# A change to a kernel

A Trainium2 kernel in raw Bass. Each change is traced through the code before it is run; then its result is given, and at the end why.

## The inputs

From the reference program:

~~~python
D_MODEL = 1024
BATCH = 1
SEQ = 256
DEPTH = 1
D_MIX = D_MODEL
CONV_WIDTH = D_MIX // 2
CONV_GROUPS = 8
CONV_K = 3
GLA_WIDTH = D_MIX - CONV_WIDTH
GLA_HEADS = 4
GLA_DV = GLA_WIDTH // GLA_HEADS
GLA_DK = GLA_DV // 2
GLA_RANK = 16
GLA_NORMALIZER = 16.0
GLA_CHUNK = 64
N_EXPERTS = 32
TOP_K = 4
D_FF = D_MODEL
SWIGLU_LIMIT = 7.0
SWIGLU_ALPHA = 1.702
MOE_BLOCK = 256
RMS_EPS = 1e-5
D_IN = 3 * CONV_WIDTH + 2 * GLA_HEADS * GLA_DK + 2 * GLA_WIDTH + GLA_RANK
kernel_name = "hybrid_conv_gla_moe_block"
_drawn_inputs = setup_inputs
def setup_inputs(seed: int = 0) -> dict:
    key = jax.random.key(seed)
    ks = jax.random.split(key, 17)
    f32 = jnp.float32
    def nrm(k, shape, scale):
        return jax.random.normal(k, shape, f32) * scale
    return {
        "x": nrm(ks[0], (BATCH, SEQ, D_MODEL), 1.0),
        "norm_mix_g": 1.0 + nrm(ks[1], (DEPTH, D_MODEL), 0.02),
        "w_in": nrm(ks[2], (DEPTH, D_MODEL, D_IN), D_MODEL ** -0.5),
        "conv_w": nrm(ks[3], (DEPTH, CONV_K, CONV_WIDTH), CONV_K ** -0.5),
        "w_gk_up": nrm(ks[4], (DEPTH, GLA_RANK, GLA_HEADS * GLA_DK), GLA_RANK ** -0.5),
        "b_gk_up": nrm(ks[5], (DEPTH, GLA_HEADS * GLA_DK), 0.1),
        "gla_norm_g": 1.0 + nrm(ks[6], (DEPTH, GLA_DV), 0.02),
        "w_out": nrm(ks[7], (DEPTH, D_MIX, D_MODEL), D_MIX ** -0.5),
        "norm_ffn_g": 1.0 + nrm(ks[8], (DEPTH, D_MODEL), 0.02),
        "w_router": nrm(ks[9], (DEPTH, D_MODEL, N_EXPERTS), D_MODEL ** -0.5),
        "b_router": nrm(ks[10], (DEPTH, N_EXPERTS), 0.01),
        "w_gate_up": nrm(ks[11], (DEPTH, N_EXPERTS, D_MODEL, 2 * D_FF), D_MODEL ** -0.5),
        "b_gate_up": nrm(ks[12], (DEPTH, N_EXPERTS, 2 * D_FF), 0.02),
        "w_down": nrm(ks[13], (DEPTH, N_EXPERTS, D_FF, D_MODEL), D_FF ** -0.5),
        "b_down": nrm(ks[14], (DEPTH, N_EXPERTS, D_MODEL), 0.02),
        "norm_final_g": 1.0 + nrm(ks[15], (D_MODEL,), 0.02),
    }
def setup_inputs(seed=0):
    import zlib
    import numpy as np
    out = dict(_drawn_inputs(seed))
    spreads = {}
    factors = {'gla_norm_g': 3.248,
     'b_router': 2.917,
     'b_gate_up': 6.225,
     'b_down': 7.204,
     'norm_final_g': 2.868}
    for name, (base, spread) in spreads.items():
        noise = np.random.default_rng([zlib.crc32(name.encode()), seed]).standard_normal(out[name].shape)
        drawn = base * np.exp(spread * noise) if base else spread * noise
        out[name] = jnp.asarray(drawn.astype(out[name].dtype))
    for name, factor in factors.items():
        out[name] = (out[name] * factor).astype(out[name].dtype)
    return out
~~~

## The kernel

This version passes the check below. Parts that the changes do not touch are left out, as marked.

~~~python
import numpy as np
import concourse.bass as bass
from concourse import mybir
from contextlib import ExitStack
P = 128
D = 1024
T = 256
TT = T // P
KT = D // P
CONV = 512
CT = CONV // P
TAPS = 3
HEADS = 4
DK = 64
DV = 128
PAIRS = HEADS // 2
CH = 64
NCH = T // CH
RANK = 16
QUAD = 32
# ... lines 21 to 33 left out
COL_BGK, COL_GLA, COL_CONV, COL_FFN = 0, 2, 3, 3 + TAPS * CT
NCOLS = COL_FFN + KT
FIRST_KS = ((0, 1), (1, 2), (2, 4), (4, KT))
GPAD = 64
CHUNK = 4096
SLOT_BYTES = 4 * CHUNK
RING = 12
BIG = 3.0e38
# ... lines 42 to 47 stand in the diff
ORDER = (FREE, 2, 3, 4, 5, 6, 7, 8, 9, 0, 1, 10)
IN_PARTS = {10: 2, 12: 4, 13: 2, 14: 2, 15: 2, 16: 2, 17: 2}
QUARTER = 256
BY_K = CHUNK // KT
# ... lines 52 to 60 left out
def mix_slot(m):
    return m % MIX_SLOTS
# ... lines 63 to 66 left out
LOAD_ORDER = load_order()
# ... lines 68 to 77 left out
        self.first, self.odd = first, odd
# ... lines 79 to 90 left out
    for g, (it, j) in enumerate(LOAD_ORDER):
# ... lines 92 to 106 left out
def build(nc, x, x_cols, cols_in, w_qk, w_in, w_gk_down, w_gk_up, w_out, w_router, b_router, w_expert, b_gate_up, w_down_last, b_down, norm_final_g, out):
# ... lines 108 to 117 left out
    with ctx:
        def sem(name):
            return ctx.enter_context(nc.semaphore(name))
        def at(name, shape, offset, dt=f32):
            return nc.alloc_sbuf_tensor_at(name, shape, dt, offset=LOW + offset)
        def row(names, offset, limit):
            made = []
            for name, shape, dt in names:
                made.append(at(name, shape, offset, dt))
                offset += -(-4 * int(np.prod(shape[1:])) // 32) * 32
            assert offset <= limit, (names[0][0], offset, limit)
            return made
        def slot_at(i):
            return KEPT + ORDER.index(i) * SLOT_BYTES
# ... lines 132 to 136 left out
        y_t = at("y_t", [P, KT, T], 8192)
# ... lines 138 to 160 left out
        table_f = at("table_f", [1, 2 * TABLE], table_at)
        br_bc, lg, left, ex = row((
            ("br_bc", [P, E], f32), ("lg", [P, TT, E], f32), ("left", [P, TT, E], f32),
            ("ex", [P, TT, E], f32)), 18432, 20480)
        gk, la, lb, e_neg, e_rem, k_rem, reset, wgk, gkl = row((
            ("gk", [P, PAIRS, T], f32), ("la", [P, PAIRS, T], f32), ("lb", [P, PAIRS, T], f32),
# ... lines 167 to 178 stand in the diff
        g_t, sil, conv, u_t = row((
            ("g_t", [P, HEADS, T], f32), ("sil", [P, HEADS, T], f32), ("conv", [P, CT, T], f32),
            ("u_t", [P, CT, T], f32)), slot_at(9), slot_end(9))
        junk = at("junk", [P, D], slot_at(9))
        diag = at("diag", [P, TT, P], slot_at(9) + 2 * 4096)
        g_h, u_pad, wr, wr_g, bc, parts_sb, ident4 = row((
# ... lines 185 to 188 left out
        h_t = g_h[:, GPAD:GPAD + KT * T].rearrange("p (k t) -> p k t", k=KT)
# ... lines 190 to 201 left out
        bank = [ctx.enter_context(nc.psum_tensor(f"bank{i}", [P, 512], f32)) for i in range(4)]
# ... lines 203 to 209 left out
        s_small = sem("small_loaded")
# ... lines 211 to 213 left out
        s_slot = [sem(f"slot{i}_loaded") for i in range(RING)]
# ... lines 215 to 218 left out
        s_v0 = sem("v_weights_first_half_loaded")
# ... lines 220 to 232 left out
        s_pj = sem("projected")
        s_pk = sem("v_kept")
        s_pkd = sem("projection_scaled")
# ... lines 236 to 241 stand in the diff
        s_cs = sem("log_sums_ready")
        s_ex = sem("decays_ready")
        s_dec = sem("decayed_ready")
        s_kt = sem("k_transposed")
        s_krow = sem("k_row_ready")
        s_kv = sem("kv_ready")
        s_st = sem("state_ready")
        s_sc = sem("scores_ready")
        s_sck = sem("scores_kept")
        s_mask = sem("scores_masked")
        s_o = sem("o_ready")
# ... lines 253 to 261 stand in the diff
        s_partk = sem("partial_logits_kept")
        s_id4 = sem("stacked_identity_ready")
        s_lg = sem("logits_ready")
# ... lines 265 to 311 left out
        s_fin = sem("out_ready_dve")
        s_fin1 = sem("out_ready_act")
        s_slot1x = sem("slot_table_ready")
# ... lines 315 to 328 stand in the diff
        @block.sync
        def _(sp):
            for i, (k0, k1) in enumerate(FIRST_KS):
                c = slice(GPAD + k0 * T if i else 0, GPAD + k1 * T)
                src = x_cols[P * c.start:P * c.stop].rearrange("(p n) -> p n", p=P)
                sp.dma_start(g_h[:, c], src).then_inc(s_xc[i], 16)
            sp.dma_start(wgk[:, :, :], w_gk_down.rearrange("p (k r) -> p k r", k=KT)).then_inc(s_small, 16)
            sp.dma_start(wgu[:, :, :], w_gk_up.rearrange("r (a p) -> r a p", p=P)).then_inc(s_small, 16)
            for t in range(TT):
                sp.dma_start(xs[:, t, :], x_v[:, t, :]).then_inc(s_x[t], 16)
            for c in range(1, MIX_CHUNKS):
                if c == MIX_SLOTS:
                    sp.dma_start(ring[FREE][:, :], w_expert[0, 0][:, 0:CHUNK]).then_inc(s_slot[FREE], 16)
                if c >= MIX_SLOTS:
                    sp.wait_ge(s_pj, PROJ.index((c - MIX_SLOTS, 1)) + 1)
                src = w_in[c - 1] if c < WO else w_out[c - WO]
                if c == VV:
                    h = slice(0, CHUNK // 2)
                    sp.dma_start(ring[mix_slot(VV)][:, h], src[:, h]).then_inc(s_v0, 16)
                    h = slice(CHUNK // 2, CHUNK)
                    sp.dma_start(ring[mix_slot(VV)][:, h], src[:, h]).then_inc(s_slot[mix_slot(VV)], 16)
                    continue
                sp.dma_start(ring[mix_slot(c)][:, :], src).then_inc(s_slot[mix_slot(c)], 16)
            def load(it, j, e, c=slice(0, CHUNK)):
                at_c = slice(j % 2 * CHUNK + c.start, j % 2 * CHUNK + c.stop)
                if isinstance(e, int):
                    src = w_expert[e, j // 2][:, at_c]
                else:
                    src = w_expert[ds(e, 1), j // 2, :, at_c].rearrange("e p n -> p (e n)")
                sp.dma_start(ring[expert_slot(it, j)][:, c], src).then_inc(s_slot[expert_slot(it, j)], 16)
            def load_loop():
                with sp.Fori(LOOP_FROM, LOOP_TO, 2) as first:
                    for odd in range(2):
                        for i in range(ITEM_CHUNKS // 2):
                            sp.wait_ge(s_used, first * ITEM_CHUNKS + (odd * ITEM_CHUNKS + 2 * i + 1 - RING + 1))
# ... lines 364 to 381 stand in the diff
                        sp.wait_ge(s_ygla, 2)
                    elif g == 7:
# ... lines 384 to 390 stand in the diff
                        sp.wait_ge(s_op, 4)
                    elif g == 11:
                        sp.wait_ge(s_lg, 2)
                    elif g not in IN_PARTS:
                        sp.wait_ge(s_used, g - RING + 1)
                    if g in IN_PARTS:
                        parts = IN_PARTS[g]
# ... lines 398 to 408 left out
                    elif (it, j) in PIECES:
                        ends = PIECES[it, j]
                        for p in range(len(ends) - 1):
                            c = slice(ends[p], ends[p + 1])
                            at_c = slice(j % 2 * CHUNK + ends[p], j % 2 * CHUNK + ends[p + 1])
                            src = w_down_last[j - 4][:, c] if (it, j // 4) == (E - 1, 1) else w_expert[it, j // 2][:, at_c]
                            sp.dma_start(ring[expert_slot(it, j)][:, c], src).then_inc(s_piece[it, j][p], 16)
# ... lines 416 to 440 left out
            def link(ins):
                steps[0] += 1
                ins.then_inc(s_pool, 1)
                pool.wait_ge(s_pool, steps[0])
# ... lines 445 to 485 left out
        def _(act_e):
            act_e.preload_act_table_set("natural_log_exp_and_others")
            for i, (k0, k1) in enumerate(FIRST_KS):
                c = slice(k0 * HALF, k1 * HALF)
                src = w_qk[P * c.start:P * c.stop].rearrange("(p n) -> p n", p=P)
                act_e.dma_start(ring[mix_slot(QK)][:, c], src).then_inc(s_qk[i], 16)
            act_e.dma_start(cols[:, :], cols_in).then_inc(s_cols, 16)
# ... lines 493 to 496 left out
            def rsqrt(t, total, plus):
                roots[0] += 1
                c = slice(t, t + 1)
                act_e.activation(lnv[:, c], total, ACT.Ln, scale=1.0 / D, bias=plus).then_inc(s_lv, 1)
                act_e.wait_ge(s_lv, roots[0])
                act_e.activation(root[:, c], lnv[:, c], ACT.Exp, scale=-0.5).then_inc(s_rs, 1)
# ... lines 503 to 515 left out
            def keep_v(n):
                i = PROJ[n][1]
                act_e.wait_ge(s_pj, n + 1)
                act_e.activation(v_row[:, i, :], bank[n % 4][:, :], ACT.Copy, scale=rstd[:, i:i + 1]).then_inc(s_pk, 1)
            act_e.wait_ge(s_gkb, 1)
            act_e.activation(la[:, :, :], gk[:, :, :], ACT.Abs).then_inc(s_sp, 1)
            act_e.wait_ge(s_sp, 1)
            act_e.activation(lb[:, :, :], la[:, :, :], ACT.Exp, scale=-1.0).then_inc(s_sp, 1)
            act_e.wait_ge(s_sp, 2)
            act_e.activation(la[:, :, :], lb[:, :, :], ACT.Ln, bias=one_c[:, 0:1]).then_inc(s_ln, 1)
            keep_v(3)
            act_e.wait_ge(s_cs, 1)
            act_e.activation(e_pos[:, :, :], lb[:, :, :], ACT.Exp, scale=1.0 / NORMALIZER).then_inc(s_ex, 1)
# ... lines 529 to 540 stand in the diff
                act_e.activation(o, bank[5 + i][:, :].rearrange("p (a t) -> p a t", a=2), ACT.Ln,
# ... lines 542 to 547 stand in the diff
                act_e.copy(h_t[:, k0:k1, t * P:(t + 1) * P],
                           dst_bank[:, c0:c0 + (k1 - k0) * P].rearrange("p (a t) -> p a t", t=P)).then_inc(s_trA, 1)
            def square_part(i, c0, c1, junk):
                act_e.wait_ge(s_x2, 2 + i + 1)
# ... lines 552 to 559 left out
            act_e.copy(parts_sb[:, :], bank[4][:, P:2 * P]).then_inc(s_partk, 1)
# ... lines 561 to 569 left out
            act_e.activation(ex[:, :, :], ex[:, :, :], ACT.Exp).then_inc(s_le, 1)
            for f in range(2):
                act_e.wait_ge(s_xg, 1)
                act_e.copy(x_row[:, f * 256:(f + 1) * 256], bank[3][:, f * 256:(f + 1) * 256]).then_inc((s_xr_a, s_xr)[f], 1)
            act_e.preload_act_table_set("sigmoid_and_others")
            def keep_gathered(it):
                act_e.wait_ge(s_xg, it + 1)
                act_e.copy(x_row[:, :], bank[3][:, :]).then_inc(s_xr, 1)
            def keep_p_t(it):
                act_e.wait_ge(s_pt, it + 1)
                act_e.copy(p_t_of(it)[:, :], bank[3][:, 0:T]).then_inc(s_ptk, 1)
            def keep_gate_up(it, h):
                act_e.wait_ge(s_used, used_after(it, 2 * h + 1))
                act_e.copy(gu_sb[:, h, :], bank[h][:, :]).then_inc(s_guk, 1)
            def sigmoid(it, h):
                act_e.wait_ge(s_gl, it * 2 + (h + 1))
                act_e.activation(act_of(it)[:, 4 * h:4 * h + 4, :], gu_b[:, 0, :, :], ACT.Sigmoid, scale=ALPHA).then_inc(s_sig, 1)
            def keep_z(it):
                act_e.wait_ge(s_dn, it + 1)
                act_e.copy(z[:, :], bank[0][:, :]).then_inc(s_z, 1)
# ... lines 590 to 652 left out
            def scale(t, c0, c1):
                act_e.activation(y_out[:, t, c0:c1], y_out[:, t, c0:c1], ACT.Copy, scale=rstd[:, t:t + 1]).then_inc(s_fin1, 1)
# ... lines 655 to 661 left out
        def _(dve):
            steps = [0]
            def link(ins):
                steps[0] += 1
                ins.then_inc(s_dve, 1)
                dve.wait_ge(s_dve, steps[0])
            made = [0]
            def rstd_of(t, total, plus):
                c = slice(t, t + 1)
                dve.tensor_scalar(var[:, c], total, -0.5 / D, plus, ALU.mult, ALU.add).then_inc(s_rstd, 1)
# ... lines 672 to 676 left out
                dve.scalar_tensor_tensor(out=rstd[:, c], in0=tmp2[:, c], scalar=1.5, in1=root[:, c],
                                         op0=ALU.add, op1=ALU.mult).then_inc(s_rstd, 1)
                dve.wait_ge(s_rstd, made[0] + 3)
                made[0] += 3
            for i, (k0, k1) in enumerate(FIRST_KS):
                dve.wait_ge(s_xc[i], 16)
                for k in range(k0, k1):
                    dve.tensor_scalar(h_t[:, k, :], h_t[:, k, :], g_mix[:, k:k + 1], None, ALU.mult).then_inc(s_h, 1)
# ... lines 685 to 691 left out
            dve.tensor_copy(bc[:, :], bank[7][:, 0:T]).then_inc(s_bck, 1)
            dve.wait_ge(s_bck, 1)
            def twice(row):
                return row[:, :].rearrange("p (a t) -> p a t", a=1).broadcast_to([P, 2, T])
            def keep_scaled(n):
                what, i = PROJ[n]
                dve.wait_ge(s_pj, n + 1)
# ... lines 699 to 711 stand in the diff
            ins.then_inc(s_gkb, 1)
            dve.wait_ge(s_const, 2)
            dve.wait_ge(s_ln, 1)
            link(dve.scalar_tensor_tensor(out=lb[:, :, :], in0=gk[:, :, :], scalar=0.0, in1=la[:, :, :],
                                          op0=ALU.min, op1=ALU.subtract))
# ... lines 717 to 723 left out
            dve.tensor_tensor(gk_c, lb_c[:, :, CH - 1:CH].broadcast_to([P, PAIRS * NCH, CH]), lb_c,
                              ALU.subtract).then_inc(s_cs, 1)
            dve.wait_ge(s_pkd, 3)
            dve.wait_ge(s_ex, 1)
            dve.scalar_tensor_tensor(out=q_dec[:, :, :], in0=qk[:, 0, :, :], scalar=DK ** -0.5, in1=e_pos[:, :, :],
                                     op0=ALU.mult, op1=ALU.mult).then_inc(s_dec, 1)
            dve.wait_ge(s_ex, 2)
# ... lines 731 to 739 stand in the diff
                for c in range(2):
                    r = slice(CH * c, CH * (c + 1))
                    dve.tensor_copy(sc[r, :, b:HEADS:2, r], src[r, :, :, r]).then_inc(s_sck, 1)
            for n in range(NCH - 1):
                dve.wait_ge(s_kv, n + 1)
                kv = bank[(6, 7, 4)[n]][:, :].rearrange("p (a b v) -> p a b v", a=PAIRS, b=2)
                for b in range(2):
# ... lines 747 to 749 left out
                    else:
                        for a in range(PAIRS):
                            last = (n + 1) * CH - 1
                            ins = dve.scalar_tensor_tensor(out=state[r, n, a, b, :], in0=state[r, n - 1, a, b, :],
                                                           scalar=e_pos[r, a, last:last + 1], in1=kv[r, a, b, :],
                                                           op0=ALU.mult, op1=ALU.add)
                ins.then_inc(s_st, 1)
# ... lines 757 to 775 stand in the diff
                        src = u_pad[:, c, j:j + T]
                        if j == 0:
                            ins = dve.tensor_scalar(conv[:, c, :], src, w, None, ALU.mult)
                        else:
# ... lines 780 to 786 stand in the diff
                link(dve.tensor_tensor(o_r[:, r, :], bank[(7, 4)[i]][:, :].rearrange("p (a t) -> p a t", a=2),
# ... lines 788 to 797 stand in the diff
                              ALU.mult).then_inc(s_wr, 1)
            dve.tensor_reduce(ident4[:, :], ident[:, :].rearrange("p (c e) -> p e c", c=SPLITS), AX.X, ALU.add).then_inc(s_id4, 1)
            def add_out(n, t, c0, c1, src):
                dve.wait_ge(s_op, n + 1)
                dve.tensor_tensor(xs[:, t, c0:c1], xs[:, t, c0:c1], src, ALU.add).then_inc(s_x2, 1)
# ... lines 803 to 833 left out
            dve.tensor_copy(h_t[:, 6:8, P:T], bank[6][:, 2 * P:4 * P].rearrange("p (a t) -> p a t", a=2)).then_inc(s_trD, 1)
# ... lines 835 to 845 left out
            dve.tensor_tensor(gates[:, :, :], ex[:, :, :],
                              ngt[:, :].rearrange("p (t a) -> p t a", a=1).broadcast_to([P, TT, E]), ALU.mult).then_inc(s_gtk, 1)
# ... lines 848 to 857 left out
            def keep_turned(it):
                dve.wait_ge(s_xT, it + 1)
                g = cols[:, COL_FFN:COL_FFN + KT].rearrange("p (a f s) -> p a f s", a=2, s=1)
                dve.tensor_tensor(x_t_of(it)[:, :, :].rearrange("p (a f) s -> p a f s", a=2),
                                  bank[3][:, :].rearrange("p (f a s) -> p a f s", f=4, a=2),
                                  g.broadcast_to([P, 2, 4, SLOTS]), ALU.mult).then_inc(s_xt, 1)
# ... lines 864 to 941 left out
            def times_g(h, t, done):
                def part(x):
# ... lines 944 to 976 left out
            def mean_square(t):
                c = slice(t, t + 1)
                dve.wait_ge(s_sq, 3 + t)
                dve.tensor_scalar(var[:, c], ssh[:, 1, c], 1.0 / D, tmp2[:, c], ALU.mult, ALU.add).then_inc(s_tot, 1)
# ... lines 981 to 992 left out
        def _(pe):
            mm = nc.tensor.matmul
            pe.wait_ge(s_ones, 1)
# ... lines 996 to 1045 stand in the diff
                    pe.wait_ge(s_h, k + 1)
                    for m in ms:
                        ins = mm(bank[m // 2][:, m % 2 * T:(m % 2 + 1) * T], w[:, k, m * P:(m + 1) * P], h_t[:, k, :],
                                 start=k == 0 and m % 2 == 0, stop=k == KT - 1, skip_group_check=True)
                return ins
            for i, (k0, k1) in enumerate(FIRST_KS):
                pe.wait_ge(s_qk[i], 16)
                if k1 < KT:
                    project_qk(range(4), range(k0, k1))
# ... lines 1055 to 1080 stand in the diff
                for b in range(2):
                    h = 2 * a + b
                    ins = mm(bank[(6, 7, 4)[n]][DK * b:DK * (b + 1), h * DV:(h + 1) * DV],
                             k_row[r, n // 2, a * P + b * DK:a * P + (b + 1) * DK],
# ... lines 1085 to 1092 left out
            for b in range(2):
                if b == 1:
                    pe.wait_ge(s_st, 1)
                r = slice(DK * b, DK * (b + 1))
                for a in range(PAIRS):
                    for t in range(TT):
                        for c in range(2):
                            c0 = (a * TT + t) * P + c * CH
                            tokens = slice(t * P + c * CH, t * P + (c + 1) * CH)
# ... lines 1102 to 1109 stand in the diff
                    for t in range(TT):
                        h = 2 * a + b
                        c0 = a * T + t * P
                        mm(bank[(7, 4)[b]][:, c0:c0 + P], v_row[:, t, h * DV:(h + 1) * DV], sc[:, t, h, :],
                           start=a == 0 and t == 0, stop=False, skip_group_check=True)
            for a in range(PAIRS):
                for n in range(1, NCH):
                    for b in range(2):
                        r = slice(DK * b, DK * (b + 1))
                        c0 = a * T + n * CH
                        ins = mm(bank[(7, 4)[b]][:, c0:c0 + CH], state[r, n - 1, a, b, :], q_dec[r, a, n * CH:(n + 1) * CH],
# ... lines 1121 to 1134 stand in the diff
                    mm(bank[1][:, 0:P], ones[:, :], before[:, :], start=True, stop=True)
            def out_project(t, n, q, js, last):
                w = ring[mix_slot(WO + n)][:, :].rearrange("p (q k c) -> p q k c", q=2, k=KT)[:, q, :, :]
                if (t, n, q) == (0, 1, 0):
                    pe.wait_ge(s_slot[mix_slot(WO + 1)], 16 * 2)
                ks = list(range(CT, KT)) + list(range(CT))
# ... lines 1141 to 1147 stand in the diff
                             start=j == 0, stop=j == KT - 1)
                if last:
                    ins.then_inc(s_op, 1)
            def transpose_x(t, k0, k1, ready):
# ... lines 1152 to 1169 left out
            def sum_parts():
                pe.wait_ge(s_partk, 1)
                mm(bank[4][:, 0:E], parts_sb[:, :], ident4[:, :], start=True, stop=True).then_inc(s_lg, 1)
# ... lines 1173 to 1199 left out
            mm(bank[5][:, 0:E], before[:, :], chosen[:, 0, :], start=True, stop=True).then_inc(s_rk, 1)
# ... lines 1201 to 1321 left out
            def scatter(it):
                pe.wait_ge(s_z, number(it) + 1)
                first = isinstance(it, int) and it == 0
# ... lines 1325 to 1462 left out
def _lay_out(inputs):
# ... lines 1464 to 1467 left out
    qk = w[:, :, col0[QK]:col0[QK] + 512].reshape(P, CHUNK)
# ... lines 1469 to 1471 left out
    first = [np.concatenate([g_mix, columns[:, 0:FIRST_KS[0][1] * T]], axis=1)]
# ... lines 1473 to 1484 left out
    last = np.asarray(inputs["w_down"])[0, E - 1].reshape(KT, P, 2, 2, QUARTER)
# ... lines 1486 to 1508 left out
~~~

## The check

Each version is built for the chip and then run in the instruction-level simulator with its race detector on. The run must end, and the outputs must be finite and agree with the reference within bounds. A version can fail by a data race, a semaphore race, a deadlock, NaN or inf, wrong values, a read of memory that it has not written, or a refusal by the build. The simulator fills memory that was never written with NaN and refuses most reads of bytes that still belong to an earlier tile. The race detector takes semaphore waits and drains, with what follows from them, as order. Queue order serves between TensorE's matmuls and transposes, except in the row-tile case below; on another engine it does not order a compute instruction's write after an earlier compute instruction's read, whatever the distance. It also counts as data races, when nothing orders them, two engines on one PSUM bank and 32-partition quadrant, reads included; two matmuls from different row tiles of one tiling mode into one bank and quadrant; and two Pool instructions in which different Q7 cores both read or both write the same 16 partitions, the cores being counted from each operand's start partition. A wait on an engine's compute instruction covers its earlier compute instructions. Most reads of SBUF or PSUM bytes last written under another tensor's name are refused, padding included.

## Change 1, to the kernel above

~~~diff
--- before.py
+++ after.py
@@ -42,6 +42,8 @@
 MIX_CHUNKS = 8
 MIX_SLOTS = 6
 QK, VV, GG, UU, CC, BB, WO = range(7)
+BLOCKED = (GG, UU, CC, BB)
+PRODUCTS, SUMS, PARTS, QUADS = 7, 4, 4, 4
 ITEM_CHUNKS = 6
 HALF = 512
 FREE = 11
@@ -167,12 +169,15 @@
             ("e_neg", [P, PAIRS, T], f32), ("e_rem", [P, PAIRS, T], f32), ("k_rem", [P, PAIRS, T], f32),
             ("reset", [P, PAIRS * NCH, CH], f32), ("wgk", [P, KT, QUAD], f32), ("gkl", [P, T], f32)),
             slot_at(6), slot_end(6))
-        qk, k_dec, q_dec, e_pos, k_row, wgu, bc2 = row((
+        qk, k_dec, q_dec, e_pos, k_row, wgu = row((
             ("qk", [P, 2, PAIRS, T], f32), ("k_dec", [P, PAIRS, 2, T], f32), ("q_dec", [P, PAIRS, T], f32),
-            ("e_pos", [P, PAIRS, T], f32), ("k_row", [P, TT, PAIRS * P], f32), ("wgu", [P, PAIRS, P], f32), ("bc2", [P, T], f32)),
+            ("e_pos", [P, PAIRS, T], f32), ("k_row", [P, TT, PAIRS * P], f32), ("wgu", [P, PAIRS, P], f32)),
             slot_at(7), slot_end(7))
         o_r = qk[:, :, :, :].rearrange("p a b t -> p (a b) t")
         o_sq = k_dec[:, :, :, :].rearrange("p a b t -> p (a b) t")
+        h_sums = at("h_sums", [P, 4, 4, P], slot_at(6))
+        parts_of = at("parts_of", [P, PARTS, 2, P], slot_at(6) + 8192)
+        w_sum = at("w_sum", [P, 4, 2 * P], slot_at(6) + 12288)
         v_row, state, sc = row((
             ("v_row", [P, TT, HEADS * DV], f32), ("state", [P, NCH - 1, PAIRS, 2, DV], f32),
             ("sc", [P, TT, HEADS, P], f32)), slot_at(8), slot_end(8))
@@ -236,6 +241,12 @@
         s_diag = sem("rstd_diagonal_ready")
         s_bc = sem("rstd_spread")
         s_bck = sem("rstd_spread_kept")
+        s_prod = sem("block_product_ready")
+        s_sum = sem("weight_sum_ready")
+        s_hs = sem("h_half_scaled")
+        s_ts = sem("h_sum_ready")
+        s_part = sem("block_product_kept")
+        s_quad = sem("quadrant_ready")
         s_gk = sem("gk_ready")
         s_gkb = sem("gk_biased")
         s_ln = sem("softplus_ready")
@@ -253,9 +264,9 @@
         s_osq = sem("o_squared")
         s_ms = sem("o_mean_ready")
         s_or = sem("o_rsqrt_ready")
-        s_sg = sem("silu_exp_ready")
+        s_sg = sem("sigmoid_of_g_ready")
+        s_sil = sem("silu_ready")
         s_ygla = sem("y_gla_ready")
-        s_yconv = sem("y_conv_ready")
         s_op = sem("out_projected")
         s_x2 = sem("x2_ready")
         s_parts = sem("partial_logits_ready")
@@ -315,14 +326,20 @@
         s_out = sem("out_stored")
         s_dve = sem("dve_step")
         s_pool = sem("pool_step")
-        PROJ = [(QK, 0), (QK, 1), ("gk", 0), (VV, 0), (VV, 1), (GG, 0), (GG, 1),
-                (UU, 0), (UU, 1), (CC, 0), (CC, 1), (BB, 0), (BB, 1)]
+        PROJ = [(QK, 0), (QK, 1), ("gk", 0), (VV, 0), (VV, 1)]
         OUT_BANK = (5, 6, 1, 2, 7)
         TURN_BANK = ((0, 3), (0, 6))
         def two_tiles(n):
             return bank[n % 4][:, :].rearrange("p (a t) -> p a t", a=2)
         def chunk_view(c, k):
             return ring[mix_slot(c)][:, :].rearrange("p (k n) -> p k n", k=k)
+        def w_block(c, m, half):
+            return chunk_view(BLOCKED[c], KT)[:, 4 * half:4 * half + 4, 2 * P * m:2 * P * (m + 1)]
+        def h_block(half, t):
+            return h_t[:, 4 * half:4 * half + 4, t * P:(t + 1) * P]
+        def quad_of(x, m, t):
+            return x[:, 2 * m:2 * m + 2, t * P:(t + 1) * P]
+        acc_a, acc_b, acc_c, acc_d = (bank[i][:, 0:2 * P].rearrange("p (a t) -> p a t", a=2) for i in (1, 2, 3, 0))
         def weights(it, j):
             return ring[expert_slot(it, j)][:, :].rearrange("p (k a n) -> p k a n", k=4, a=2)
         block = ctx.enter_context(nc.Block())
@@ -364,18 +381,17 @@
                             sp.dma_start(ring_pair[odd * ITEM_CHUNKS // 2 + i][:, :],
                                          w_expert[ds(first + odd, 1), i].rearrange("e p n -> p (e n)")).then_inc(
                                              s_slot[signal_slot(InLoop(first, odd), 2 * i)], 16)
-            for g, (it, j) in enumerate(LOAD_ORDER):
+            for g in [0, 1, 2, 7, 3, 4, 5, 6] + list(range(8, len(LOAD_ORDER))):
+                it, j = LOAD_ORDER[g]
                 if it in PAIRED:
                     if g == LOOP_FROM * ITEM_CHUNKS:
                         load_loop()
                     continue
                 if g > 0:
                     if g < 5:
-                        sp.wait_ge(s_pj, PROJ.index((g + 1, 1)) + 1)
+                        sp.wait_ge(s_prod, PRODUCTS * g)
                     elif g == 5:
-                        sp.wait_ge(s_dec, 3)
-                        sp.wait_ge(s_ex, 3)
-                        sp.wait_ge(s_kt, 1)
+                        sp.wait_ge(s_quad, QUADS * len(BLOCKED))
                     elif g == 6:
                         sp.wait_ge(s_o, 2)
                         sp.wait_ge(s_ms, 2)
@@ -384,7 +400,7 @@
                         sp.wait_ge(s_o, 2)
                     elif g == 8:
                         sp.wait_ge(s_ygla, 2)
-                        sp.wait_ge(s_yconv, 2)
+                        sp.wait_ge(s_quad, QUADS * len(BLOCKED))
                     elif g == 9:
                         sp.wait_ge(s_op, 3)
                     elif g == 10:
@@ -529,12 +545,26 @@
             act_e.activation(e_neg[:, :, :], lb[:, :, :], ACT.Exp, scale=-1.0 / NORMALIZER).then_inc(s_ex, 1)
             act_e.activation(e_rem[:, :, :], gk[:, :, :], ACT.Exp, scale=1.0 / NORMALIZER).then_inc(s_ex, 1)
             keep_v(4)
-            act_e.wait_ge(s_pkd, 5)
-            act_e.activation(sil[:, :, :], g_t[:, :, :], ACT.Exp, scale=-1.0).then_inc(s_sg, 1)
+            def keep_part(c, p, product, src):
+                act_e.wait_ge(s_prod, PRODUCTS * c + product)
+                act_e.copy(parts_of[:, p, :, :], src).then_inc(s_part, 1)
+            def keep_parts(c):
+                act_e.wait_ge(s_quad, QUADS * c)
+                keep_part(c, 0, 1, acc_a)
+                keep_part(c, 1, 3, acc_c)
+                keep_part(c, 2, 4, acc_d)
+                keep_part(c, 3, 5, acc_a)
+            keep_parts(0)
+            act_e.preload_act_table_set("sigmoid_and_others")
+            act_e.wait_ge(s_quad, QUADS)
+            act_e.activation(sil[:, :, :], g_t[:, :, :], ACT.Sigmoid).then_inc(s_sg, 1)
+            act_e.preload_act_table_set("natural_log_exp_and_others")
+            keep_parts(1)
             for i in range(2):
                 act_e.wait_ge(s_o, i + 1)
                 act_e.activation(o_sq[:, 2 * i:2 * i + 2, :], bank[(7, 4)[i]][:, :].rearrange("p (a t) -> p a t", a=2),
                                  ACT.Square).then_inc(s_osq, 1)
+            keep_parts(2)
             for i in range(2):
                 act_e.wait_ge(s_ms, i + 1)
                 o = o_r[:, 2 * i:2 * i + 2, :]
@@ -542,6 +572,7 @@
                                  scale=1.0 / DV, bias=eps_c[:, 0:1]).then_inc(s_ol, 1)
                 act_e.wait_ge(s_ol, i + 1)
                 act_e.activation(o, o, ACT.Exp, scale=-0.5).then_inc(s_or, 1)
+            keep_parts(3)
             def keep_x2(n, t, k0, k1, dst_bank):
                 act_e.wait_ge(s_tr, n + 1)
                 c0 = k0 % 4 * P
@@ -699,13 +730,50 @@
                 if what == "gk":
                     dve.tensor_tensor(gkl[:, :], bank[n % 4][:, 0:T], bc[:, :], ALU.mult).then_inc(s_pkd, 1)
                     return
-                if what == UU:
-                    dve.wait_ge(s_bck, 2)
-                dst = qk[:, i, :, :] if what == QK else {GG: g_t, UU: u_t}[what][:, 2 * i:2 * i + 2, :]
-                dve.tensor_tensor(dst, two_tiles(n), twice(bc2 if what == UU else bc), ALU.mult).then_inc(s_pkd, 1)
+                dve.tensor_tensor(qk[:, i, :, :], two_tiles(n), twice(bc), ALU.mult).then_inc(s_pkd, 1)
+            def scale_h(t):
+                dve.wait_ge(s_pj, PROJ.index((VV, t)) + 1)
+                c = slice(t * P, (t + 1) * P)
+                dve.tensor_tensor(h_t[:, :, c], h_t[:, :, c], bc[:, c].rearrange("p (k t) -> p k t", k=1).broadcast_to([P, KT, P]),
+                                  ALU.mult).then_inc(s_hs, 1)
+            def sum_1(c):
+                dve.wait_ge(s_slot[mix_slot(BLOCKED[c])], 16)
+                if c > 0:
+                    dve.wait_ge(s_prod, PRODUCTS * (c - 1) + 3)
+                dve.tensor_tensor(w_sum[:, :, :], w_block(c, 1, 0), w_block(c, 1, 1), ALU.add).then_inc(s_sum, 1)
+            def sum_3(c):
+                dve.tensor_tensor(w_block(c, 1, 0), w_block(c, 0, 0), w_block(c, 1, 0), ALU.subtract).then_inc(s_sum, 1)
+            def sum_2(c):
+                dve.wait_ge(s_sum, SUMS * c + 1)
+                dve.wait_ge(s_prod, PRODUCTS * c + 1)
+                dve.tensor_tensor(w_block(c, 0, 0), w_sum[:, :, :], w_block(c, 0, 0), ALU.subtract).then_inc(s_sum, 1)
+            def sum_4(c):
+                dve.wait_ge(s_sum, SUMS * c + 3)
+                dve.wait_ge(s_prod, PRODUCTS * c + 2)
+                dve.tensor_tensor(w_block(c, 0, 1), w_block(c, 0, 1), w_block(c, 0, 0), ALU.subtract).then_inc(s_sum, 1)
+            def quadrant(c, m, t, product, src, part):
+                dst = quad_of((g_t, u_t, u_pad[:, :, TAPS - 1:], y_t)[c], m, t)
+                dve.wait_ge(s_prod, PRODUCTS * c + product)
+                ins = dve.tensor_tensor(dst, src, parts_of[:, part, :, :], ALU.add)
+                if BLOCKED[c] in (CC, BB):
+                    link(ins)
+                    ins = dve.tensor_tensor(dst, dst, quad_of(u_t if BLOCKED[c] == CC else conv, m, t), ALU.mult)
+                ins.then_inc(s_quad, 1)
+            def quad_11(c):
+                dve.wait_ge(s_part, PARTS * c + 1)
+                quadrant(c, 0, 0, 2, acc_b, 0)
+            def quad_22(c):
+                dve.wait_ge(s_part, PARTS * c + 3)
+                link(dve.tensor_tensor(parts_of[:, 1, :, :], parts_of[:, 1, :, :], parts_of[:, 2, :, :], ALU.add))
+                dve.wait_ge(s_part, PARTS * c + 4)
+                quadrant(c, 1, 1, 5, parts_of[:, 3, :, :], 1)
+            def quad_21(c):
+                dve.wait_ge(s_part, PARTS * c + 4)
+                quadrant(c, 1, 0, 6, acc_d, 3)
+            def quad_12(c):
+                quadrant(c, 0, 1, 7, acc_c, 3)
             for n in (2, 0, 1):
                 keep_scaled(n)
-            dve.tensor_tensor(bc2[:, :], bc[:, :], bc[:, :], ALU.mult).then_inc(s_bck, 1)
             dve.wait_ge(s_gk, 1)
             for a in range(PAIRS):
                 ins = dve.tensor_scalar(gk[:, a, :], bank[4][:, a * T:(a + 1) * T], cols[:, a:a + 1], None, ALU.add)
@@ -731,9 +799,27 @@
             dve.tensor_tensor(k_dec[:, :, 0, :], qk[:, 1, :, :], e_neg[:, :, :], ALU.mult).then_inc(s_dec, 1)
             dve.wait_ge(s_ex, 3)
             dve.tensor_tensor(k_rem[:, :, :], qk[:, 1, :, :], e_rem[:, :, :], ALU.mult).then_inc(s_dec, 1)
+            scale_h(0)
+            sum_1(0)
+            sum_3(0)
+            scale_h(1)
+            dve.wait_ge(s_hs, 2)
+            dve.tensor_tensor(h_sums[:, 0, :, :], h_block(0, 1), h_block(0, 0), ALU.subtract).then_inc(s_ts, 1)
+            dve.tensor_tensor(h_sums[:, 1, :, :], h_block(1, 1), h_block(0, 1), ALU.subtract).then_inc(s_ts, 1)
+            sum_2(0)
+            dve.wait_ge(s_ts, 1)
+            dve.tensor_tensor(h_sums[:, 2, :, :], h_block(1, 1), h_sums[:, 0, :, :], ALU.subtract).then_inc(s_ts, 1)
+            dve.wait_ge(s_ts, 3)
+            dve.tensor_tensor(h_sums[:, 3, :, :], h_block(1, 0), h_sums[:, 2, :, :], ALU.subtract).then_inc(s_ts, 1)
+            sum_4(0)
             dve.wait_ge(s_kt, 1)
             dve.tensor_copy(k_row[:, :, :].rearrange("p t n -> p (t n)"), bank[5][:, :]).then_inc(s_krow, 1)
-            keep_scaled(5)
+            quad_11(0)
+            sum_1(1)
+            quad_22(0)
+            quad_21(0)
+            sum_3(1)
+            quad_12(0)
             def keep_scores(b):
                 dve.wait_ge(s_sc, b + 1)
                 src = bank[5 + b][:, :].rearrange("p (a t c) -> p t a c", a=PAIRS, t=TT)
@@ -757,19 +843,19 @@
                 dve.wait_ge(s_st, n + 1)
             keep_scores(0)
             keep_scores(1)
-            keep_scaled(6)
+            sum_2(1)
+            sum_4(1)
+            quad_11(1)
+            sum_1(2)
             dve.wait_ge(s_sg, 1)
-            link(dve.tensor_scalar(sil[:, :, :], sil[:, :, :], 1.0, None, ALU.add))
-            link(dve.reciprocal(sil[:, :, :], sil[:, :, :]))
-            link(dve.tensor_tensor(sil[:, :, :], sil[:, :, :], g_t[:, :, :], ALU.mult))
-            link(dve.tensor_scalar(sil[:, :, :], sil[:, :, :], cols[:, COL_GLA:COL_GLA + 1], None, ALU.mult))
-            for n in (7, 8):
-                keep_scaled(n)
-            for i in range(2):
-                r = slice(2 * i, 2 * i + 2)
-                dve.wait_ge(s_pkd, 6 + i)
-                dve.wait_ge(s_pj, 10 + i)
-                link(dve.tensor_tensor(u_pad[:, r, TAPS - 1:], two_tiles(9 + i), u_t[:, r, :], ALU.mult))
+            dve.wait_ge(s_quad, QUADS)
+            dve.scalar_tensor_tensor(out=sil[:, :, :], in0=sil[:, :, :], scalar=cols[:, COL_GLA:COL_GLA + 1], in1=g_t[:, :, :],
+                                     op0=ALU.mult, op1=ALU.mult).then_inc(s_sil, 1)
+            sum_3(2)
+            quad_22(1)
+            quad_21(1)
+            quad_12(1)
+            def convolve(i):
                 for j in range(TAPS):
                     for c in range(2 * i, 2 * i + 2):
                         w = cols[:, COL_CONV + j * CT + c:COL_CONV + j * CT + c + 1]
@@ -780,7 +866,22 @@
                             ins = dve.scalar_tensor_tensor(out=conv[:, c, :], in0=src, scalar=w, in1=conv[:, c, :],
                                                            op0=ALU.mult, op1=ALU.add)
                     link(ins)
-                link(dve.tensor_tensor(conv[:, r, :], conv[:, r, :], twice(bc), ALU.mult))
+            sum_2(2)
+            sum_4(2)
+            dve.wait_ge(s_quad, 2 * QUADS)
+            quad_11(2)
+            sum_1(3)
+            sum_3(3)
+            quad_22(2)
+            quad_21(2)
+            dve.wait_ge(s_quad, 2 * QUADS + 3)
+            convolve(1)
+            quad_12(2)
+            dve.wait_ge(s_quad, 2 * QUADS + 4)
+            convolve(0)
+            sum_2(3)
+            sum_4(3)
+            dve.wait_ge(s_sil, 1)
             for i in range(2):
                 r = slice(2 * i, 2 * i + 2)
                 dve.wait_ge(s_or, i + 1)
@@ -788,10 +889,10 @@
                                        o_r[:, r, :], ALU.mult))
                 dve.tensor_tensor(y_t[:, CT + i:KT:2, :], o_r[:, r, :], sil[:, i:HEADS:2, :],
                                   ALU.mult).then_inc(s_ygla, 1)
-            for i in range(2):
-                r = slice(2 * i, 2 * i + 2)
-                dve.wait_ge(s_pj, 12 + i)
-                dve.tensor_tensor(y_t[:, r, :], two_tiles(11 + i), conv[:, r, :], ALU.mult).then_inc(s_yconv, 1)
+            quad_11(3)
+            quad_22(3)
+            quad_21(3)
+            quad_12(3)
             dve.wait_ge(s_late, 16 * 2)
             dve.tensor_tensor(wr_g[:, :, :], wr[:, :, :],
                               cols[:, COL_FFN:COL_FFN + KT].rearrange("p (k a) -> p k a", a=1).broadcast_to([P, KT, E]),
@@ -996,50 +1097,70 @@
             for _ in range(8):
                 mm(bank[7][:, 0:P], ones[:, :], ones[:, :], start=True, stop=True)
             pe.wait_ge(s_const, 1)
-            def project(n, ks=range(KT)):
-                what, i = PROJ[n]
-                dst = bank[n % 4]
-                if 0 not in ks:
-                    pass
-                elif n in (7, 8):
-                    pe.wait_ge(s_pk, n - 6)
-                elif n >= 4:
-                    pe.wait_ge(s_pkd, min(n - 2, 3) if n < 7 else n - 5)
-                if what == "gk":
-                    pe.wait_ge(s_small, 16 * 2)
-                    for r in range(KT * QUAD // P):
-                        for c in range(P // QUAD):
-                            k = r * (P // QUAD) + c
-                            ins = mm(dst[c * QUAD:(c + 1) * QUAD, 0:T], wgk[:, k, :], h_t[:, k, :],
-                                     start=r == 0, stop=r == KT * QUAD // P - 1)
+            def project_gk():
+                pe.wait_ge(s_small, 16 * 2)
+                for r in range(KT * QUAD // P):
+                    for c in range(P // QUAD):
+                        k = r * (P // QUAD) + c
+                        ins = mm(bank[2][c * QUAD:(c + 1) * QUAD, 0:T], wgk[:, k, :], h_t[:, k, :],
+                                 start=r == 0, stop=r == KT * QUAD // P - 1)
+                ins.then_inc(s_pj, 1)
+            def project_v(t, ks):
+                w = chunk_view(VV, KT)
+                for k in ks:
+                    if t == 0 and k == 0:
+                        pe.wait_ge(s_v0, 16)
+                    if t == 0 and k == KT // 2:
+                        pe.wait_ge(s_slot[mix_slot(VV)], 16)
+                    if t == 1 and k == 0:
+                        pe.wait_ge(s_pkd, 2)
+                    ins = mm(bank[(3, 0)[t]][:, :], h_t[:, k, t * P:(t + 1) * P], w[:, k, :], start=k == 0, stop=k == KT - 1)
+                if KT - 1 in ks:
                     ins.then_inc(s_pj, 1)
-                    return
-                if i == 0 and 0 in ks:
-                    if what == VV:
-                        pe.wait_ge(s_v0, 16)
-                    else:
-                        pe.wait_ge(s_slot[mix_slot(what)], 16)
-                w = chunk_view(what, KT)
-                if what == VV:
-                    for k in ks:
-                        if i == 0 and k == KT // 2:
-                            pe.wait_ge(s_slot[mix_slot(VV)], 16)
-                        ins = mm(dst[:, :], h_t[:, k, i * P:(i + 1) * P], w[:, k, :], start=k == 0, stop=k == KT - 1)
-                    if KT - 1 not in ks:
-                        return
+            def multiply(acc, w, h, first, last):
+                for m in range(2):
+                    for k in range(4):
+                        ins = mm(acc[:, m, :], w[:, k, m * P:(m + 1) * P], h[:, k, :],
+                                 start=first and m == 0 and k == 0, stop=last and k == 3, skip_group_check=True)
+                ins.then_inc(s_prod, 1)
+            def project_blocked(c):
+                quads, parts, sums = QUADS * c, PARTS * c, SUMS * c
+                pe.wait_ge(s_slot[mix_slot(BLOCKED[c])], 16)
+                if c == 0:
+                    pe.wait_ge(s_pkd, 3)
+                    pe.wait_ge(s_hs, 1)
                 else:
-                    for m in range(2):
-                        for k in range(KT):
-                            if (m, k) == (1, KT // 2):
-                                if n == 6:
-                                    pe.wait_ge(s_pk, 2)
-                                elif n == 8:
-                                    pe.wait_ge(s_st, 3)
-                                elif n == 12:
-                                    pe.wait_ge(s_slot[mix_slot(WO)], 16)
-                            ins = mm(dst[:, m * T:(m + 1) * T], w[:, k, (2 * i + m) * P:(2 * i + m + 1) * P],
-                                     h_t[:, k, :], start=k == 0, stop=k == KT - 1)
-                ins.then_inc(s_pj, 1)
+                    pe.wait_ge(s_part, parts)
+                    pe.wait_ge(s_quad, quads - 3)
+                multiply(acc_a, w_block(c, 0, 0), h_block(0, 0), True, False)
+                multiply(acc_b, w_block(c, 0, 1), h_block(1, 0), True, True)
+                pe.wait_ge(s_sum, sums + 1)
+                if c == 0:
+                    pe.wait_ge(s_pk, 1)
+                    pe.wait_ge(s_ts, 1)
+                else:
+                    pe.wait_ge(s_quad, quads)
+                multiply(acc_c, w_sum, h_sums[:, 0, :, :], True, False)
+                pe.wait_ge(s_sum, sums + 2)
+                if c == 0:
+                    pe.wait_ge(s_pk, 2)
+                    pe.wait_ge(s_ts, 2)
+                multiply(acc_d, w_block(c, 1, 0), h_sums[:, 1, :, :], True, False)
+                pe.wait_ge(s_sum, sums + 3)
+                pe.wait_ge(s_part, parts + 1)
+                if c == 0:
+                    pe.wait_ge(s_ts, 3)
+                multiply(acc_a, w_block(c, 0, 0), h_sums[:, 2, :, :], False, True)
+                pe.wait_ge(s_part, parts + 3)
+                if c == 0:
+                    pe.wait_ge(s_ts, 4)
+                multiply(acc_d, w_block(c, 1, 1), h_sums[:, 3, :, :], False, True)
+                pe.wait_ge(s_sum, sums + 4)
+                if c == 1:
+                    pe.wait_ge(s_st, 3)
+                elif c == 3:
+                    pe.wait_ge(s_slot[mix_slot(WO)], 16)
+                multiply(acc_c, w_block(c, 0, 1), h_block(1, 1), False, True)
             def project_qk(ms, ks):
                 w = chunk_view(QK, KT)
                 for k in ks:
@@ -1055,26 +1176,25 @@
                 else:
                     project_qk((0, 1), range(k0, k1)).then_inc(s_pj, 1)
                     project_qk((2, 3), range(k0, k1)).then_inc(s_pj, 1)
-            project(2)
+            project_gk()
             pe.wait_ge(s_diag, 2)
             for t in range(TT):
                 ins = mm(bank[7][:, t * P:(t + 1) * P], ones[:, :], diag[:, t, :], start=True, stop=True)
             ins.then_inc(s_bc, 1)
-            project(3, range(2))
+            project_v(0, range(2))
             pe.wait_ge(s_pkd, 1)
             for a in range(PAIRS):
                 ins = mm(bank[4][:, a * T:(a + 1) * T], wgu[:, a, :], gkl[:, :], start=True, stop=True)
             ins.then_inc(s_gk, 1)
-            project(3, range(2, KT))
-            project(4)
+            project_v(0, range(2, KT))
+            project_v(1, range(KT))
             pe.wait_ge(s_dec, 3)
             for t in range(TT):
                 for a in range(PAIRS):
                     ins = nc.tensor.transpose(bank[5][:, (t * PAIRS + a) * P:(t * PAIRS + a + 1) * P],
                                               k_rem[:, a, t * P:(t + 1) * P], ident[:, :])
             ins.then_inc(s_kt, 1)
-            project(5)
-            project(6)
+            project_blocked(0)
             pe.wait_ge(s_krow, 1)
             def outer(n, a):
                 r = slice(CH * (n % 2), CH * (n % 2 + 1))
@@ -1102,8 +1222,7 @@
                             ins = mm(bank[5 + b][c * CH:(c + 1) * CH, c0:c0 + CH], k_dec[r, a, 0, tokens],
                                      q_dec[r, a, tokens], start=True, stop=True)
                 ins.then_inc(s_sc, 1)
-            project(7)
-            project(8)
+            project_blocked(1)
             pe.wait_ge(s_mask, 2)
             for b in range(2):
                 for a in range(PAIRS):
@@ -1121,14 +1240,12 @@
                                  start=False, stop=a == 1 and n == NCH - 1, skip_group_check=True)
                         if a == 1 and n == NCH - 1:
                             ins.then_inc(s_o, 1)
-            project(9)
-            project(10)
+            project_blocked(2)
             for i in range(2):
                 pe.wait_ge(s_osq, i + 1)
                 mm(bank[5 + i][:, :], ones[:, :], o_sq[:, 2 * i:2 * i + 2, :].rearrange("p a t -> p (a t)"),
                    start=True, stop=True).then_inc(s_ms, 1)
-            project(11)
-            project(12)
+            project_blocked(3)
             pe.wait_ge(s_ygla, 2)
             def idle(n):
                 for _ in range(n):
@@ -1141,7 +1258,9 @@
                 for j in js:
                     k = ks[j]
                     if t == 0 and n == 0 and k in (0, 2):
-                        pe.wait_ge(s_yconv, k // 2 + 1)
+                        pe.wait_ge(s_quad, QUADS * 3 + k + 1)
+                    if t == 1 and n == 0 and k == 0:
+                        pe.wait_ge(s_quad, QUADS * 4)
                     dst = bank[OUT_BANK[4 if (t, n, q) == (1, 1, 1) else 2 * t + n]]
                     c0 = 0 if (t, n) == (1, 1) else 256 * q
                     ins = mm(dst[:, c0:c0 + 256], y_t[:, k, t * P:(t + 1) * P], w[:, k, :],
~~~

### Trace

1. Hunks in order.
- Constants BLOCKED, PRODUCTS=7, SUMS=PARTS=QUADS=4.
- bc2 dropped; h_sums, parts_of, w_sum laid over slot 6.
- New semaphores s_prod, s_sum, s_hs, s_ts, s_part, s_quad, s_sil; s_yconv gone.
- PROJ cut to five entries; views w_block, h_block, quad_of; acc_a..acc_d on banks 1, 2, 3, 0, columns 0:256.
- SP: load order 0,1,2,7,3..., waits on s_prod and s_quad.
- ACT: keep_parts(0..3), Sigmoid into sil.
- DVE: scale_h, sum_1..4, quad_*, h_sums, convolve.
- PE: project_gk, project_v, multiply, project_blocked; out_project waits on s_quad.

2. PROJ lookups. `PROJ.index((c - MIX_SLOTS, 1))` for c=6,7 gives (QK,1) and (VV,1), both kept. scale_h finds (VV,0), (VV,1): s_pj 4 and 5. PE posts 2+1+2=5. No build error.

3. Slot 6 space: h_sums 4·4·128·4=8192, parts_of 4·2·128·4=4096 at 8192, w_sum 4·256·4=4096 at 12288. Total 16384 = SLOT_BYTES; it fits exactly.

4. What lay in those bytes. Old row, 2048 bytes each: gk 0, la 2048, lb 4096, e_neg 6144, e_rem 8192, k_rem 10240, reset 12288; wgk 14336–15360; gkl 15360–16384.
- h_sums covers gk, la, lb, e_neg. parts_of covers e_rem, k_rem. w_sum covers reset, wgk, gkl.
- Must a later write wait for earlier readers? w_sum is written by sum_1(0). PE reads of wgk: covered by s_pj 4 in scale_h(0). PE read of gkl: DVE waited s_gk. DVE read of reset in the scan: its lines are left out, but later DVE waits follow ACT's s_ex, which follows s_cs, a later DVE instruction. Closed.
- h_sums[0] (0–2048, gk) and [1] (la), [2] (lb), [3] (e_neg, 6144–8192): ACT readers covered by `dve.wait_ge(s_ex, 3)`. DVE's own read of e_neg in k_dec: `dve.wait_ge(s_hs, 2)` waits on a later DVE instruction and covers it.
- parts_of[0] at 8192 (e_rem), [2] at 10240 (k_rem). keep_part(0,0) waits s_prod 1; product 1 follows `pe.wait_ge(s_dec, 3)` and the transposes that read k_rem. Both readers are covered.

5. Algebra. W blocks Amh, H blocks Bht. P1=A00B00 (a), P2=A01B10 (b). S1=A10+A11, T1=B01−B00, P3=S1T1 (c). S3=A00−A10, T2'=B11−B01, P4 (d). S2=S1−A00, T2=B11−T1, P5: a=P1+S2T2=U2. T4=B10−T2, P6: d=P4+A11T4. S4=A01−S2, P7: c=P3+S4B11.
- C11=P2+P1. C22=U2+P3+P4. C21=P6acc+U2. C12=P7acc+U2. These are Winograd's forms: C21=U2+P4+A11(B10−T2) matches U3−A22(T2−B21). Quadrants (0,0), (1,1), (1,0), (0,1) agree with m,t.
- h_t is now scaled by rstd, so u·c carries rstd² and b carries rstd, replacing bc2 and the dropped `twice(bc)` multiply. q, k, gk, v matmuls finish first: scale_h(t) waits s_pj 4+t, and V1 reads only tile 1.

6. PSUM flags. `start=first and m == 0 and k == 0`: the Trainium skill, PSUM, states first_mm clears the whole bank's bits, so m=1 overwrites then adds. Later groups with first=False add to set bits, and the hardware allows a synchronised mid-group read. Sound.

7. DVE same-engine hazards.
- sum_3(c) writes w_block(c,1,0), which sum_1(c) read. Queue order does not order a write after a read on DVE. For c=0 the code is `sum_1(0)` then `sum_3(0)` directly. sum_3 has no wait at all: `dve.tensor_tensor(w_block(c, 1, 0), w_block(c, 0, 0), w_block(c, 1, 0), ALU.subtract)`. sum_1 reads `w_block(c, 1, 0)` and posts s_sum, but nothing waits on s_sum 1 before sum_3; the first such wait is in sum_2, later.
- Does another wait between them cover it? Between `sum_1(0)` and `sum_3(0)` there is no instruction. sum_1's own waits come before it. So the write of ring slot 2, k 0..3, columns 256:512 follows the read of the same bytes with no semaphore. The check names exactly this as unordered, whatever the distance.
- Does the passing code show such a pattern unguarded? `la` written by Ln after its read by Exp is guarded by `wait_ge(s_sp, 2)`; in-place DVE chains use link or plain waits. No printed counter-case weakens the rule.
- The output of sum_3 is also one of its own inputs, which does not remove the earlier read by a different instruction. For c=1 quad_22's link sits between; for c=2 the only waits between are s_sg and s_quad 4, both before sum_1(2) in effect; for c=3 they are adjacent. So c=0, 2, 3 race on every schedule.

8. Does anything fail earlier, such as a deadlock? DVE before sum_3(0): scale_h(0) needs s_pj 4, sum_1(0) needs slot 2 at 16, loaded by SP without waits. Both are met. So the run reaches sum_3(0).

9. Remaining places, briefly.
- sum_2 writes w_block(c,0,0), read by sum_3 and by PE product 1. PE: s_prod 7c+1. DVE: for c=0, `wait_ge(s_hs, 2)` covers sum_3(0). For c=2, quad_22(1)'s link covers. For c=3 likewise.
- sum_4 waits s_sum 4c+3 and product 2: closed.
- Bank 1: product 1 (c=0) waits s_pkd 3; product 5 waits s_part 1. Bank 2 for c>0: `s_quad, quads - 3` covers quad_11. Banks 3 and 0: s_quad quads. Bank 0 after ACT's part 2 and DVE's quad_21: product 6 waits s_part +3, quad_21 waits product 6 and s_part +4.
- quad_12 reads bank 3 after ACT's part 1, covered by s_part +4.
- Progress for c=1: PE needs sum_1(1), issued after quad_11(0); s_quad 4 from quad_12(0); s_st 3 from the state loop, before sum_2(1). ACT keep_parts(1) precedes the o squares; PE o follows product 14. No cycle seen. For c=2, ACT keep_parts(2) follows s_o, posted before project_blocked(2). For c=3, DVE waits s_or, which needs s_ms, posted before project_blocked(3); sum_2(3) needs product 22. No cycle.
- SP g=1..4 waits s_prod 7g, covering PE reads of slots 2..5; DVE sums precede product 7c+7 via s_sum +4. g=5 waits all 16 quadrants, covering slot 6.
- out_project: k=0 waits s_quad 13 (m0,t0), k=2 waits 15 (m1,t0), t=1 waits 16. Correct.
- The mask lines and the u_pad padding writer are left out.

10. Weighing. The algebra, space, banks and progress close. The one open fault is sum_3 overwriting w_block(c,1,0) after sum_1's read with no wait, first at c=0, certain on every schedule under the stated rule. The forecast is a data race on ring slot 2 in SBUF.

Verdict before the run: it fails with a data race (chance of passing: 10 in 100).

### Result

The version passed the check. It also gave the right result on a Trainium2 chip.

## Why change 1 passed

A near version failed with a data race:

~~~text
PsumBankConflict: PSUM bank conflict (core 0): Activation READ(bank1) and the earlier PE WRITE(bank1) both use PSUM bank 1, partitions 0-31, and nothing orders them: the earlier instruction is PE instruction #88 and engine Activation is only synchronized with PE instructions through #80.
Prior Instruction I-1798 :  PE Matmult out=[dt.float32@bank1_set+384:[[512, 128], [1, 128]]] in=[dt.float32@g_h_137_set+1856:[[2112, 128], [1, 128]], dt.float32@ring0_49_set+7808:[[8192, 128], [1, 128]]] start_tensor_calc=False stop_tensor_calc=True tile_size=(128, 128) tile_position=(0, 0)  update:S[block_product_ready]++1
[cut]
~~~

From that version to this one (the hunks that bear on the fault; 2 others are left out):

~~~diff
--- before.py
+++ after.py
@@ -328,5 +328,4 @@
         s_pool = sem("pool_step")
         PROJ = [(QK, 0), (QK, 1), ("gk", 0), (VV, 0), (VV, 1)]
-        BLOCK_BANKS = ((1, 2), (3, 0), (1, 2), (3, 0))
         OUT_BANK = (5, 6, 1, 2, 7)
         TURN_BANK = ((0, 3), (0, 6))
@@ -341,6 +340,5 @@
         def quad_of(x, m, t):
             return x[:, 2 * m:2 * m + 2, t * P:(t + 1) * P]
-        def region(c, b, r):
-            return bank[BLOCK_BANKS[c][b]][:, r * 2 * P:(r + 1) * 2 * P]
+        acc_a, acc_b, acc_c, acc_d = (bank[i][:, 0:2 * P].rearrange("p (a t) -> p a t", a=2) for i in (1, 2, 3, 0))
         def weights(it, j):
             return ring[expert_slot(it, j)][:, :].rearrange("p (k a n) -> p k a n", k=4, a=2)
@@ -550,11 +548,11 @@
             def keep_part(c, p, product, src):
                 act_e.wait_ge(s_prod, PRODUCTS * c + product)
-                act_e.copy(parts_of[:, p, :, :], src.rearrange("p (a t) -> p a t", a=2)).then_inc(s_part, 1)
+                act_e.copy(parts_of[:, p, :, :], src).then_inc(s_part, 1)
             def keep_parts(c):
                 act_e.wait_ge(s_quad, QUADS * c)
-                keep_part(c, 0, 1, region(c, 0, 0))
-                keep_part(c, 1, 3, region(c, 1, 0))
-                keep_part(c, 2, 4, region(c, 1, 1))
-                keep_part(c, 3, 5, region(c, 0, 0))
+                keep_part(c, 0, 1, acc_a)
+                keep_part(c, 1, 3, acc_c)
+                keep_part(c, 2, 4, acc_d)
+                keep_part(c, 3, 5, acc_a)
             keep_parts(0)
             act_e.preload_act_table_set("sigmoid_and_others")
@@ -1119,46 +1118,48 @@
                 if KT - 1 in ks:
                     ins.then_inc(s_pj, 1)
-            def multiply(dst, w, h, first, last):
+            def multiply(acc, w, h, first, last):
                 for m in range(2):
                     for k in range(4):
-                        ins = mm(dst[:, m * P:(m + 1) * P], w[:, k, m * P:(m + 1) * P], h[:, k, :],
+                        ins = mm(acc[:, m, :], w[:, k, m * P:(m + 1) * P], h[:, k, :],
                                  start=first and m == 0 and k == 0, stop=last and k == 3, skip_group_check=True)
                 ins.then_inc(s_prod, 1)
             def project_blocked(c):
+                quads, parts, sums = QUADS * c, PARTS * c, SUMS * c
                 pe.wait_ge(s_slot[mix_slot(BLOCKED[c])], 16)
                 if c == 0:
                     pe.wait_ge(s_pkd, 3)
                     pe.wait_ge(s_hs, 1)
-                elif c == 1:
+                else:
+                    pe.wait_ge(s_part, parts)
+                    pe.wait_ge(s_quad, quads - 3)
+                multiply(acc_a, w_block(c, 0, 0), h_block(0, 0), True, False)
+                multiply(acc_b, w_block(c, 0, 1), h_block(1, 0), True, True)
+                pe.wait_ge(s_sum, sums + 1)
+                if c == 0:
+                    pe.wait_ge(s_pk, 1)
+                    pe.wait_ge(s_ts, 1)
+                else:
+                    pe.wait_ge(s_quad, quads)
+                multiply(acc_c, w_sum, h_sums[:, 0, :, :], True, False)
+                pe.wait_ge(s_sum, sums + 2)
+                if c == 0:
                     pe.wait_ge(s_pk, 2)
-                else:
-                    pe.wait_ge(s_quad, QUADS * (c - 1))
-                multiply(region(c, 0, 0), w_block(c, 0, 0), h_block(0, 0), True, False)
-                multiply(region(c, 0, 1), w_block(c, 0, 1), h_block(1, 0), False, True)
-                pe.wait_ge(s_sum, SUMS * c + 1)
-                if c == 0:
-                    pe.wait_ge(s_ts, 1)
-                multiply(region(c, 1, 0), w_sum, h_sums[:, 0, :, :], True, False)
-                pe.wait_ge(s_sum, SUMS * c + 2)
-                if c == 0:
                     pe.wait_ge(s_ts, 2)
-                multiply(region(c, 1, 1), w_block(c, 1, 0), h_sums[:, 1, :, :], False, False)
-                pe.wait_ge(s_sum, SUMS * c + 3)
-                pe.wait_ge(s_part, PARTS * c + 1)
+                multiply(acc_d, w_block(c, 1, 0), h_sums[:, 1, :, :], True, False)
+                pe.wait_ge(s_sum, sums + 3)
+                pe.wait_ge(s_part, parts + 1)
                 if c == 0:
                     pe.wait_ge(s_ts, 3)
-                multiply(region(c, 0, 0), w_block(c, 0, 0), h_sums[:, 2, :, :], False, True)
-                pe.wait_ge(s_part, PARTS * c + 3)
+                multiply(acc_a, w_block(c, 0, 0), h_sums[:, 2, :, :], False, True)
+                pe.wait_ge(s_part, parts + 3)
                 if c == 0:
                     pe.wait_ge(s_ts, 4)
-                multiply(region(c, 1, 1), w_block(c, 1, 1), h_sums[:, 3, :, :], False, True)
-                pe.wait_ge(s_sum, SUMS * c + 4)
-                if c == 0:
-                    pe.wait_ge(s_pk, 2)
-                elif c == 1:
+                multiply(acc_d, w_block(c, 1, 1), h_sums[:, 3, :, :], False, True)
+                pe.wait_ge(s_sum, sums + 4)
+                if c == 1:
                     pe.wait_ge(s_st, 3)
                 elif c == 3:
                     pe.wait_ge(s_slot[mix_slot(WO)], 16)
-                multiply(region(c, 1, 0), w_block(c, 0, 1), h_block(1, 1), False, True)
+                multiply(acc_c, w_block(c, 0, 1), h_block(1, 1), False, True)
             def project_qk(ms, ks):
                 w = chunk_view(QK, KT)
~~~

The riskiest place is PSUM, where ACT copies partial sums while PE keeps multiplying. The line that keeps it right is `acc_a, acc_b, acc_c, acc_d = (bank[i][:, 0:2 * P]... for i in (1, 2, 3, 0))`, one bank per accumulator. `keep_part(c, 0, 1, acc_a)` waits only for product 1 and reads bank 1, while product 2 goes to bank 2. PE returns to bank 1 only after `pe.wait_ge(s_part, parts + 1)`.

The near version put products 1 and 2 in `region(c, 0, 0)` and `region(c, 0, 1)`, two halves of one bank: bank 1 for c=0 and 2, bank 3 for c=1 and 3. The message's matmul I-1798 writes `bank1_set+384` and reads `g_h_137_set+1856`, which is 64 + 7·256, the last k of `h_block(1, 0)`. It posts `block_product_ready`, so it ends product 2. ACT was synchronized through #80, and #88 is 8 matmuls later, one `multiply`. The ACT reader is cut from the message and is likely the first `keep_part`.

The rule comes from the message and from the Trainium skill, PSUM: two engines on one bank and quadrant collide even at disjoint columns. They agree. The near version on a chip: not run.

The unguarded `sum_1`, `sum_3` pair stands in the passing version and was not reported. The chip result was right, which shows no harm in that run only.

The trace in hindsight. Step 7 went wrong: "So c=0, 2, 3 race on every schedule." Its facts hold, since no wait between `sum_1` and `sum_3` there covers the read in `sum_1`. It assumed that the check's wording on a write after a read covers this pair. The run disagrees and prints no reason.

The likely difference is in the code. `sum_3` is in place: it reads `w_block(c, 1, 0)` itself and overwrites it. The step dismissed this in one sentence. The Trainium skill, PSUM, calls VectorE's queue strict FIFO. Its VectorE page measures stale data for read after write and does not say anything on this case.

The step's support from `la` is true but proves nothing: `act_e.wait_ge(s_sp, 2)` is needed anyway, because Ln reads the `lb` that Exp wrote.

Step 9 skipped `sum_2(1)`, which `dve.wait_ge(s_st, n + 1)` covers. The trace listed the four banks but never said that they keep `keep_part` clear of product 2.

To carry over. When one engine copies a partial sum out of PSUM while PE goes on, list the bank of every matmul issued before the next wait on that copy; disjoint columns of one bank do not separate them. An in-place VectorE update placed right after another VectorE read of the same bytes passed here without a wait, so it is not a certain race.
